# A change to a kernel

A Trainium2 kernel in Tile. Each change is traced through the code before it is run; then its result is given, and at the end why.

## The inputs

From the reference program:

~~~python
D_MODEL = 2048
BATCH = 1
SEQ = 256
DEPTH = 1
W_RWKV = D_MODEL // 4
HEAD_DIM_RWKV = 64
N_HEADS_RWKV = W_RWKV // HEAD_DIM_RWKV
LORA_DECAY = 64
LORA_ICLR = 64
LORA_VRES = 32
LORA_GATE = 128
RWKV_GN_EPS = 64e-5
W_GDN = D_MODEL // 4
HEAD_DIM_GDN = 128
N_HEADS_GDN = W_GDN // HEAD_DIM_GDN
CONV_WIDTH = 4
GDN_CHUNK = 64
W_DIFF = D_MODEL // 2
HEAD_DIM_DIFF = 64
N_HEADS_DIFF = W_DIFF // (2 * HEAD_DIM_DIFF)
Q_BLOCK = 128
RWKV_COLS = 3 * W_RWKV + LORA_DECAY + LORA_ICLR + LORA_GATE
GDN_COLS = 4 * W_GDN + 2 * N_HEADS_GDN
DIFF_COLS = 3 * W_DIFF
N_IN = RWKV_COLS + GDN_COLS + DIFF_COLS
MIX_WIDTH = W_RWKV + W_GDN + W_DIFF
FFN_HIDDEN = -(-8 * D_MODEL // (3 * 256)) * 256
NORM_EPS = 1e-6
kernel_name = "hybrid_rwkv7_gdn_diffattn_block"
_first_inputs = setup_inputs
_narrow_inputs = setup_inputs
~~~

The reference program's inputs, by name, type and shape:

~~~text
x: float32 [1, 256, 2048]
attn_norm_w: float32 [1, 2048]
w_in: float32 [1, 2048, 6920]
w_vres_a: float32 [0, 2048, 32]
mu_rwkv: float32 [1, 1792]
mu_vres: float32 [0, 32]
rwkv_w0: float32 [1, 512]
rwkv_w_lora_b: float32 [1, 64, 512]
rwkv_a0: float32 [1, 512]
rwkv_a_lora_b: float32 [1, 64, 512]
rwkv_g_lora_b: float32 [1, 128, 512]
rwkv_v0: float32 [0, 512]
rwkv_v_lora_b: float32 [0, 32, 512]
rwkv_k_k: float32 [1, 512]
rwkv_k_a: float32 [1, 512]
rwkv_r_k: float32 [1, 8, 64]
rwkv_ln_w: float32 [1, 512]
rwkv_ln_b: float32 [1, 512]
gdn_conv_w: float32 [1, 4, 1536]
gdn_A_log: float32 [1, 4]
gdn_dt_bias: float32 [1, 4]
gdn_norm_w: float32 [1, 128]
diff_q_norm_w: float32 [1, 64]
diff_k_norm_w: float32 [1, 64]
diff_lambda_q1: float32 [1, 64]
diff_lambda_k1: float32 [1, 64]
diff_lambda_q2: float32 [1, 64]
diff_lambda_k2: float32 [1, 64]
diff_subln_w: float32 [1, 128]
w_out: float32 [1, 2048, 2048]
ffn_norm_w: float32 [1, 2048]
w_ffn_in: float32 [1, 2048, 11264]
w_ffn_out: float32 [1, 5632, 2048]
~~~

## The kernel

This version passes the check below. Parts that the changes do not touch are left out, as marked.

~~~python
from contextlib import ExitStack
import numpy as np
import concourse.bass as bass
import concourse.tile as tile
from concourse import mybir
F32 = mybir.dt.float32
F32R = mybir.dt.float32r
AF = mybir.ActivationFunctionType
ALU = mybir.AluOpType
AX = mybir.AxisListType
PSUM = bass.MemoryType.PSUM
P = 128
T = 256
D = 2048
KT = D // P
H_RW, N_RW = 8, 64
H_G = 4
H_D = 8
FFN = 5632
NH = FFN // P
COL_RW = 0
COL_G = 1792
COL_D = 3848
EPS = 1e-6
GN_EPS = 64e-5
CDEC = float(np.exp(-0.5))
OSPLIT = 8
TOKB = 4
NORM_AT = 8
AY = 2
WARM = 5
AHEAD = 2
FIRST = 8
PARTS = (12, 8, 8, 8, 8)
SEVEN = (1, 3, 5)
START = ((0, 1), (1, 1)) + tuple((k, 2) for k in range(2, 16, 2))
SET_NLE = "natural_log_exp_and_others"
SET_SIG = "sigmoid_and_others"
SET_SILU = "silu_and_others"
VCOLS = {}
def _vec_layout():
    off = 0
    for name, n in (
        ("attn_w", 16), ("ffn_w", 16), ("mu", 14), ("w0", 4), ("a0", 4), ("k_k", 4), ("k_a", 4),
        ("r_k", 4), ("ln_w", 4), ("ln_b", 4), ("conv", 48), ("qn", 1), ("kn", 1), ("gn", 1),
        ("sub", 1), ("lq1", 1), ("lk1", 1), ("lq2", 1), ("lk2", 1), ("alog", 4), ("dtb", 4),
    ):
        VCOLS[name] = (off, n)
        off += n
    return off
NV = _vec_layout()
CCOLS = {}
def _constants():
    parts = []
    off = 0
    def add(name, a):
        nonlocal off
        CCOLS[name] = (off, a.shape[1])
        off += a.shape[1]
        parts.append(a.astype(np.float32))
# ... lines 61 to 73 left out
    add("eps", np.tile(np.array([[EPS, GN_EPS, np.log(P ** -0.5)]]), (P, 1)))
    return np.ascontiguousarray(np.concatenate(parts, 1))
CONST = _constants()
EYE32 = np.ascontiguousarray(np.tile(np.eye(32, dtype=np.float32).reshape(1, 32, 32), (64, 1, 1)))
class Queue:
    def __init__(self, tc, eng):
        self.tc, self.eng, self.on, self.last = tc, eng, False, None
    def __getattr__(self, name):
        call = getattr(self.eng, name)
        def queued(*a, **kw):
            r = call(*a, **kw)
            ins = getattr(r, "ins", r)
            if self.on:
                if self.last is not None:
                    self.tc.add_manual_dep(
                        ins, self.last.name,
                        mybir.DependencyInfo(mybir.DependencyClass.NoSync, mybir.DependencyReason.DATA),
                        reason="order of the source")
                self.last = ins
            return r
        return queued
class Acts:
    def __init__(self, tc, eng):
        self.tc, self.nc, self.eng = tc, tc.nc, eng
        self.cur, self.pre, self.members = None, None, []
    def _dep(self, frm, to):
        self.tc.add_manual_dep(
            frm, to.name,
            mybir.DependencyInfo(mybir.DependencyClass.NoSync, mybir.DependencyReason.DATA),
            reason="table window")
    def window(self, name):
        if name == self.cur:
            return
        ins = self.nc.scalar.preload_act_table_set(name)
        ins = getattr(ins, "ins", ins)
        for m in self.members:
            self._dep(ins, m)
        if self.pre is not None:
            self._dep(ins, self.pre)
        self.cur, self.pre, self.members = name, ins, []
    def __call__(self, out, in_, func, **kw):
        r = self.eng.activation(out, in_, func, **kw)
        i = getattr(r, "ins", r)
        self._dep(i, self.pre)
        self.members.append(i)
        return r
def trunk(tc, A, out, dbg=None):
    nc = tc.nc
    V, S, G, TE = Queue(tc, nc.vector), Queue(tc, nc.scalar), nc.gpsimd, Queue(tc, nc.tensor)
    act = Acts(tc, S)
    def show(name, ap):
        if dbg is not None:
            dbg(tc, name, ap)
    def pool(name, bufs=1, side="left", space=None):
        kw = {} if space is None else {"space": space}
        if space is None:
            kw["side"] = side
        cm = tc.tile_pool(name=name, bufs=bufs, **kw)
        return cm, cm.__enter__()
    def close(cm):
        cm.__exit__(None, None, None)
    cm_const, pc = pool("const")
# ... lines 136 to 139 left out
    def nm(s):
        uid[0] += 1
        return f"{s}_{uid[0]}"
    def mmbank():
        return mm_pool.tile([P, 512], F32, tag="mm", name=nm("mm"))
    def rwbank():
        return rw_ps.tile([P, 512], F32, tag="rw", name=nm("rw"))
    tog = [0, 0]
    def gdbank(i=None):
        if i is None:
            tog[1] ^= 1
            i = tog[1]
        return gd_ps.tile([P, 512], F32, tag=f"gd{i}", name=nm("gd"))
    def anybank():
        tog[0] ^= 1
        return rwbank() if tog[0] else gdbank()
    cst = pc.tile([P, CONST.shape[1]], F32, name="cst")
    vec = pc.tile([P, NV], F32, name="vec")
    def C(name):
        o, n = CCOLS[name]
        return cst[:, o:o + n]
    def vcol(name, j=0, n=1):
        o, _ = VCOLS[name]
        return vec[:, o + j:o + j + n]
    ident = C("ident")
    eps_c = C("eps")[:, 0:1]
    gneps_c = C("eps")[:, 1:2]
    lnsc_c = C("eps")[:, 2:3]
    drv = pc.tile([P, 64], F32, name="drv")
# ... lines 169 to 172 left out
    ones1 = pc.tile([P, P], F32R, name="ones1")
    rst = pc.tile([P, 12], F32, name="rst")
    rs1, lnr1, rsq64, ss2, rs2 = rst[:, 0:2], rst[:, 2:4], rst[:, 4:6], rst[:, 6:8], rst[:, 8:10]
    ssq = pc.tile([P, 8], F32, name="ssq")
    cm_raw, p_raw = pool("raw", 4)
    cm_hi, p_hi = pool("hi", 4)
    cm_lo, p_lo = pool("lo", 4)
    LA = 3
    units = []
    def unit(w, cols, k0, nk):
        wv = w.rearrange("(k p) c -> p k c", p=P)
        units.append(([wv[:, k0:k0 + nk, c:c + n] for c, n in cols], nk, [n for _, n in cols]))
        return len(units) - 1
    raws, staged = {}, {}
    state = {"fetched": 0, "next": 0}
    def fetch_upto(i):
        while state["fetched"] <= min(i, len(units) - 1):
# ... lines 190 to 192 left out
            if u < 2 * len(START):
                raw = p_x.tile([P, 1024], F32, tag="raw", name=nm("raw"), bufs=FIRST + 1)
            else:
                raw = p_raw.tile([P, 1024], F32, tag="raw", name=nm("raw"))
# ... lines 197 to 202 left out
    def stage_upto(i):
        fetch_upto(min(i + FIRST - LA, 2 * len(START) - 1))
        fetch_upto(i)
        while state["next"] <= min(i, len(units) - 1):
            u = state["next"]
            srcs, nk, ns = units[u]
            n = sum(ns)
            hi = p_hi.tile([P, 1024], F32R, tag="hi", name=nm("hi"))
            lo = p_lo.tile([P, 1024], F32R, tag="lo", name=nm("lo"))
            r, h, l = raws.pop(u), hi[:, :nk * n], lo[:, :nk * n]
            S.copy(h, r)
            V.tensor_tensor(l, r, h.bitcast(F32), op=ALU.subtract)
            staged[u] = (h.rearrange("p (k c) -> p k c", c=n), l.rearrange("p (k c) -> p k c", c=n))
            state["next"] += 1
    def take(u):
        stage_upto(u + LA)
        return staged.pop(u)
    w_in, w_out, w_fi, w_fo = A["w_in"], A["w_out"], A["w_ffn_in"], A["w_ffn_out"]
    def chunk(w, col, k0=0, k1=KT, koff=0):
        return [(unit(w, [(col, 512)], koff + k, 2), k, 2) for k in range(k0, k1, 2)]
    plan = {"rk": [], "lora": []}
# ... lines 224 to 226 left out
    for name, col in (("rr", 0), ("rv", 1024)):
        plan[name] = chunk(w_in, col)
    for i, name in ((3, "gz"), (0, "gq"), (1, "gk"), (2, "gv")):
        plan[name] = chunk(w_in, COL_G + 512 * i)
# ... lines 231 to 238 left out
    jobs = []
    def spawn(gen, steps=0):
        jobs.append(gen)
        for _ in range(steps):
            advance(gen)
        return gen
    def advance(gen):
        if gen not in jobs:
            return False
        try:
            next(gen)
            return True
        except StopIteration:
            jobs.remove(gen)
            return False
    def finish(gen):
        while gen in jobs:
            tick()
    def tick():
        for g in list(jobs):
            advance(g)
    def after(first, then):
        first, then = getattr(first, "ins", first), getattr(then, "ins", then)
        act._dep(then, first)
    def products(banks, ul, i, xs, n=512, parts=False):
        u, k0, nk = ul[i]
        wh, wl = take(u)
        if parts:
            seq = [(t, k, p_) for k in range(nk) for p_ in range(3) for t in range(2)]
        else:
            seq = [(t, k, p_) for t in range(2) for k in range(nk) for p_ in (0, 2, 1)]
        seen = [0, 0]
        for t, k, p_ in seq:
            seen[t] += 1
            xh, xl = xs(k0 + k)
            state["mm"] = TE.matmul(banks[t][:, 0:n], lhsT=(xl if p_ == 1 else xh)[:, t * P:(t + 1) * P],
                                    rhs=(wl if p_ == 2 else wh)[:, k, :], start=(i == 0 and seen[t] == 1),
                                    stop=(i == len(ul) - 1 and seen[t] == 3 * nk))
    def proj(ul, xs):
        banks = [mmbank(), mmbank()]
        for i in range(len(ul)):
            products(banks, ul, i, xs)
            tick()
        return banks
    def rsq(out_, in_, scale=1.0, bias=None, b2=None):
        act(out_, in_, AF.Ln, scale=scale, bias=eps_c[:in_.shape[0]] if bias is None else bias)
        if b2 is None:
            act(out_, out_, AF.Exp, scale=-0.5)
        else:
            act(out_, out_, AF.Exp, scale=-0.5, bias=b2)
    cm_hT, p_hT = pool("hT")
    hTh = p_hT.tile([P, KT, T], F32R, name="hTh")
    hTl = p_hT.tile([P, KT, T], F32R, name="hTl")
    cm_l, p_l = pool("lora")
    lora = p_l.tile([P, 512], F32, name="lora")
    glora = p_l.tile([P, 512], F32, name="glora")
    xs1 = p_l.tile([P, T], F32, name="xs1")
    def hx(k):
        return hTh[:, k, :], hTl[:, k, :]
# ... lines 298 to 302 left out
    for _ in range(WARM):
# ... lines 304 to 306 left out
    def load_x():
        xTs = {}
        def fetch_x(q):
            if q < len(START):
                k0, n = START[q]
                xTs[q] = p_x.tile([P, 2, T], F32, tag="xT", name=nm("xT"), bufs=FIRST // 2 + 1)
                (nc.sync if q else nc.scalar).dma_start(xTs[q][:, 0:n, :], xT_in[:, k0:k0 + n, :])
                fetch_upto(2 * q + 1)
        for q in range(FIRST // 2):
            fetch_x(q)
        for q, (k0, n) in enumerate(START):
            fetch_x(q + FIRST // 2)
            xT = xTs.pop(q)
            xsq = p_x.tile([P, 2, T], F32, tag="xsq", name=nm("xsq"), bufs=2)
            for j in range(n):
                k = k0 + j
                S.activation(hTh[:, k, :], xT[:, j, :], AF.Copy, scale=vcol("attn_w", k))
                V.scalar_tensor_tensor(hTl[:, k, :], xT[:, j, :], vcol("attn_w", k), hTh[:, k, :].bitcast(F32),
                                       op0=ALU.mult, op1=ALU.subtract)
            act(xsq[:, 0:n, :], xT[:, 0:n, :], AF.Square)
            for j in range(n):
# ... lines 328 to 332 left out
        nc.sync.dma_start(cst, A["const"])
        yield
        nc.sync.dma_start(lora[0:64, :], A["w_lora_b"])
        nc.sync.dma_start(lora[64:128, :], A["a_lora_b"])
        nc.sync.dma_start(glora, A["g_lora_b"])
    def first_norm():
        b = rwbank()
# ... lines 340 to 343 left out
        act(rs1, lnr1, AF.Exp, scale=-0.5)
        V.tensor_tensor(rsq64, rs1, rs1, op=ALU.mult)
# ... lines 346 to 376 left out
    sgx = prq.tile([P, T], F32, name="sgx")
    bon = prq.tile([P, 4, T], F32, name="bon")
    Yt = prq.tile([P, 2, 512], F32, name="Yt")
    gns = prq.tile([P, 2, 32], F32, name="gns")
    cm_rw, pr = pool("rwp")
    KKR = pr.tile([P, 4, 4, 2, 64], F32, name="KKR")
    AH = pr.tile([P, 4, 2, 4, 128], F32, name="AH")
    KBt = pr.tile([P, 3, 4, 128], F32, name="KBt")
    VU = pr.tile([P, 4, 8, 64], F32, name="VU")
    XT = pr.tile([P, 32, 64], F32, name="XT")
    Pm = pr.tile([P, 32, 32], F32, name="Pm")
# ... lines 388 to 391 left out
    Sbd = pr.tile([P, 4, 128], F32, name="Sbd")
    PC = pr.tile([P, 4, 4], F32, name="PC")
    stmp = pr.tile([P, 4, 64], F32, name="stmp")
    cm_re, pe = pool("rwe", side="right")
    rT = pe.tile([P, 4, T], F32, name="rT")
    kT = pe.tile([P, 4, T], F32, name="kT")
    vT = pe.tile([P, 4, T], F32, name="vT")
    cs = pe.tile([P, 4, T], F32, name="cs")
    Pr = pe.tile([P, 4, 4, 65], F32, name="Pr")
    Pi = pe.tile([P, 4, T], F32, name="Pi")
    aT = pe.tile([P, 4, T], F32, name="aT")
    kk = pe.tile([P, 4, T], F32, name="kk")
    tmp4 = pe.tile([P, 4, T], F32, name="tmp4")
    KB = pe.tile([P, 4, 4, 2, 64], F32, name="KB")
# ... lines 406 to 414 left out
    def tokens(banks, n=512):
        res = []
        for t in range(2):
            tk = p_tok.tile([P, 512], F32, tag="tok", name=nm("tok"), bufs=TOKB)
            S.activation(tk[:, 0:n], banks[t][:, 0:n], AF.Copy, scale=rs1[:, t:t + 1])
            res.append(tk)
        return res
    def turned(toks, i, bank):
        for j in range(2):
            for t in range(2):
                TE.transpose(bank[:, j * T + t * P:j * T + (t + 1) * P],
                             toks[t][:, (2 * i + j) * P:(2 * i + j + 1) * P], ident)
        return bank
    def shift_evac(bank, j, ct, dst):
        src = bank[:, j * T:(j + 1) * T]
        S.activation(dst, src, AF.Copy, scale=omu[:, ct:ct + 1])
        V.scalar_tensor_tensor(dst[:, 1:T], src[:, 0:T - 1], vcol("mu", ct), dst[:, 1:T],
                               op0=ALU.mult, op1=ALU.add)
    def v16(t):
        return t.rearrange("p a (c t) -> p (a c) t", t=64)
# ... lines 435 to 456 left out
    def fill_rw(scr):
        for bl in range(2):
            nc.scalar.dma_start(scr[32 * bl:32 * bl + 32].rearrange("c s t -> s c t"),
                                AHf[64 + 32 * bl:96 + 32 * bl, :, 64 + 32 * bl:96 + 32 * bl])
    def drain_rw(scr2):
        for bl in range(2):
            nc.scalar.dma_start(XT[64 + 32 * bl:96 + 32 * bl, :, 32 * bl:32 * bl + 32],
                                scr2[32 * bl:32 * bl + 32].rearrange("c s t -> s c t"))
# ... lines 465 to 487 left out
        act(Pi, cs, AF.Exp, scale=CDEC)
# ... lines 489 to 507 left out
    def rw_ka():
        for ct in range(4):
            V.tensor_scalar(tmp4[:, ct, :], aT[:, ct, :], vcol("k_a", ct), oka[:, ct:ct + 1],
                            op0=ALU.mult, op1=ALU.add)
        V.tensor_tensor(kT, kT, tmp4, op=ALU.mult)
        yield
        V.tensor_tensor(KBv[:, :, 0, :], v16(kT), v16(Pi), op=ALU.mult)
        V.tensor_tensor(aT, kk, aT, op=ALU.mult)
        yield
        V.tensor_tensor(KKRv[:, :, 1, :], v16(kk), PrV[:, :, 0:64], op=ALU.mult)
        V.scalar_tensor_tensor(KBv[:, :, 1, :], v16(aT), -1.0, v16(Pi), op0=ALU.mult, op1=ALU.mult)
# ... lines 519 to 571 left out
    def rw_recur():
# ... lines 573 to 590 left out
        def hh(par, hp):
            return 2 * hp + par
        def read(c, which, rows):
            b = rwbank()
            for hp in range(4):
                if c > 0:
                    TE.matmul(b[rows, hp * P:(hp + 1) * P], lhsT=KKR[:, hp, c, which, :], rhs=Sbd[:, hp, :],
                              start=(hp == 0), stop=False, skip_group_check=True)
            for h in range(8):
                TE.matmul(b[rows, h * 64:(h + 1) * 64], lhsT=AH[:, c, h % 2, h // 2, 64 * which:64 * which + 64],
                          rhs=VU[:, c, h, :], start=(c == 0 and h == 0), stop=True, skip_group_check=True)
            return b[rows, :]
        up = slice(64, 128)
        for c in range(4):
            yield
            b = read(c, 1, up)
            RH = pr.tile([P, 8, 64], F32, tag="RH", name=nm("RH"), bufs=1)
# ... lines 608 to 634 left out
    def await_(key):
        while key not in ready:
            yield
        return ready.pop(key)
    def rw_job():
        yield from rw_k((yield from await_("rk")))
        yield from rw_lora((yield from await_("lora")))
        yield from rw_ka()
        yield from rw_r((yield from await_("rr")))
        fs = spawn(forward_sub(64, fill_rw, drain_rw, Fa, Fx, Ft, 2))
        yield from rw_v((yield from await_("rv")))
        ready["rw_v"] = True
        while fs in jobs:
            yield
        yield from rw_recur()
# ... lines 650 to 660 left out
    qkv = pg.tile([P, 12, T], F32, name="qkv")
    zs = pg.tile([P, 2, 512], F32, name="zs")
# ... lines 663 to 666 left out
    def conv(toks, ct0):
        for i in range(2):
            yield
            b = turned(toks, i, gdbank())
            for j in range(2):
                ct = ct0 + 2 * i + j
                src = b[:, j * T:(j + 1) * T]
                acc = pg.tile([P, T], F32, tag="cacc", name=nm("cacc"), bufs=2)
# ... lines 675 to 685 left out
    mixh_a = p_mixrg.tile([P, 8, T], F32R, name="mixh_a")
    mixl_a = p_mixrg.tile([P, 8, T], F32R, name="mixl_a")
    cm_d, pd_ = pool("diff")
    cm_g2, pg2 = pool("gdn2", side="right")
    vtok = pg2.tile([P, 2, 4, 128], F32, name="vtok")
    NT = pg2.tile([P, 2, 4, 128], F32, name="NT")
    AT = pg2.tile([P, 2, 4, 128], F32, name="AT")
    ET = pg2.tile([P, 2, 4, 128], F32, name="ET")
    XG = pg2.tile([P, 8, 128], F32, name="XG")
    XN = pg2.tile([P, 8, 64], F32, name="XN")
    PG = pg2.tile([P, 8, 64], F32, name="PG")
    kdec = pg2.tile([P, 4, 128], F32, name="kdec")
    egc = pg2.tile([P, 4, 128], F32, name="egc")
    sm = pg2.tile([P, 8, 8], F32, name="sm")
    rso = pg2.tile([P, 2, 4], F32, name="rso")
    S1 = ET[:, 0, :, :]
    RG = ET[:, 1, :, :]
# ... lines 703 to 710 left out
    def rw_post():
        for t in range(2):
# ... lines 713 to 717 left out
            sq = p_mixrg.tile([P, 512], F32, tag="sq", name=nm("sq"), bufs=1)
# ... lines 719 to 723 left out
        for i in range(2):
            yield
            b = turned([Yt[:, t, :] for t in range(2)], i, rwbank())
            y2 = p_mixrg.tile([P, 512], F32, tag="y2", name=nm("y2"), bufs=1)
# ... lines 728 to 742 left out
    def gdn_front():
        V.tensor_tensor(ax, ab[:, :, 0:4], vcol("dtb", 0, 4).unsqueeze(1).to_broadcast([P, 2, 4]), op=ALU.add)
        act(ex, ax, AF.Abs)
        act(ex, ex, AF.Exp, scale=-1.0)
        act(ex, ex, AF.Ln, bias=1.0)
        V.scalar_tensor_tensor(sp, ax, 0.0, ex, op0=ALU.max, op1=ALU.add)
        V.tensor_tensor(gg, sp, negA.unsqueeze(1).to_broadcast([P, 2, 4]), op=ALU.mult)
        act(beta, ab[:, :, 4:8], AF.Exp, scale=-1.0)
        V.tensor_scalar(beta, beta, 1.0, None, op0=ALU.add)
        V.reciprocal(beta, beta)
        V.tensor_scalar(nbeta, beta, -1.0, None, op0=ALU.mult)
        def squares(i):
            sq = pg2.tile([P, 512], F32, tag="gsq", name=nm("gsq"), bufs=2)
            sqh = pg2.tile([P, 512], F32R, tag="gsqh", name=nm("gsqh"), bufs=1)
            sql = pg2.tile([P, 512], F32R, tag="gsql", name=nm("gsql"), bufs=1)
            act(sq, qkv[:, 2 * i:2 * i + 2, :].rearrange("p a t -> p (a t)"), AF.Square)
            S.copy(sqh, sq)
            V.tensor_tensor(sql, sq, sqh.bitcast(F32), op=ALU.subtract)
            return sq, sqh, sql
        def l2(i, sqs):
            sq, sqh, sql = sqs
            x2 = qkv[:, 2 * i:2 * i + 2, :].rearrange("p a t -> p (a t)")
            b = gdbank()
            TE.matmul(b, lhsT=ones1, rhs=sqh, start=True, stop=False)
            TE.matmul(b, lhsT=ones1, rhs=sql, start=False, stop=True)
            rsq(sq, b, b2=lnsc_c if i < 2 else None)
            V.tensor_tensor(x2, x2, sq, op=ALU.mult)
# ... lines 770 to 809 left out
        def fill_g(scr):
            for bl in range(4):
                r = slice(32 * bl, 32 * bl + 32)
                nc.scalar.dma_start(scr[8 * bl:8 * bl + 8].rearrange("c s t -> s c t"), NTf[r, :, r])
        def drain_g(scr2):
            for bl in range(4):
                r = slice(32 * bl, 32 * bl + 32)
                nc.scalar.dma_start(XG[r, :, r], scr2[8 * bl:8 * bl + 8].rearrange("c s t -> s c t"))
# ... lines 818 to 840 left out
    def gdn_final():
# ... lines 842 to 879 left out
        for c in range(2):
# ... lines 881 to 908 left out
            sq = pg2.tile([P, 512], F32, tag="gsq", name=nm("gsq"), bufs=2)
# ... lines 910 to 927 left out
    def diff_evac(j, banks, res):
        qns = []
        for t in range(2):
# ... lines 931 to 934 left out
            qn = p_tok.tile([P, 512], F32, tag="tok", name=nm("qn"), bufs=TOKB)
            ss = pd_.tile([P, 8], F32, tag="dss", name=nm("dss"), bufs=2)
# ... lines 937 to 953 left out
    def attention(g, qT, kT_, v_):
        for i in range(2):
            nk = 1 if i == 0 else 2
            W = nk * P
            mask = C("maskD")[:, P:2 * P] if i == 0 else C("maskD")
            s = [pdr.tile([P, 4, T], F32, tag=f"s{m}", name=nm("s"), bufs=1) for m in range(2)]
            st = pdr.tile([P, 2, 4, 4], F32, tag="st", name=nm("st"), bufs=2)
# ... lines 961 to 992 left out
            for k in range(nk):
# ... lines 994 to 996 left out
                pt = pdr.tile([P, 4, P], F32, tag=f"pt{k}", name=nm("pt"), bufs=1)
# ... lines 998 to 1005 left out
            on = pdr.tile([P, 4, P], F32, tag="on", name=nm("on"), bufs=1)
# ... lines 1007 to 1026 left out
    def load_x2():
        for n in range(4):
            for t in range(2):
                nc.sync.dma_start(x2[t][:, 512 * n:512 * (n + 1)], x_in[t][:, 512 * n:512 * (n + 1)])
                yield
    R = {}
    def side_job():
# ... lines 1034 to 1037 left out
        while rp in jobs:
# ... lines 1039 to 1042 left out
        x2 = [p_x2.tile([P, D], F32, name=f"xr{t}") for t in range(2)]
        p_x2.tile([P, 40], F32, name="gap")
        R["dr"], pdr = pool("diffr", side="right")
        mixh_d = pdr.tile([P, 8, T], F32R, name="mixh_d")
        mixl_d = pdr.tile([P, 8, T], F32R, name="mixl_d")
# ... lines 1048 to 1053 left out
    x2 = pdr = mixh_d = mixl_d = None
    sj = spawn(side_job(), 1)
    for g in range(2):
        ops = []
        for j in range(3):
            banks = proj(plan["d", g, j], hx)
            if j == 2:
                res = pd_.tile([P, 2, 512], F32, tag="dv", name=nm("dv"), bufs=2)
            else:
                res = pd_.tile([P, 4, T], F32, tag=f"dqk{j}", name=nm("dqk"), bufs=2)
# ... lines 1064 to 1066 left out
    def mixs(k):
        if k < 8:
            return mixh_a[:, k, :], mixl_a[:, k, :]
        return mixh_d[:, k - 8, :], mixl_d[:, k - 8, :]
    def until(key):
        while key not in ready:
            tick()
# ... lines 1074 to 1092 left out
    for key in ("oA", "oB"):
        if key == "oB":
            finish(sj)
        for n in range(4):
            banks = proj(plan[key, n], mixs)
            for t in range(2):
                o = x2[t][:, 512 * n:512 * (n + 1)]
                V.tensor_tensor(o, o, banks[t], op=ALU.add)
                if key == "oB":
                    junk = p_tok.tile([P, 512], F32, tag="tok", name=nm("junk"), bufs=TOKB)
# ... lines 1103 to 1106 left out
    act(rs2, ss2, AF.Ln, scale=1.0 / D, bias=eps_c)
    act(rs2, rs2, AF.Exp, scale=-0.5)
# ... lines 1109 to 1114 left out
    cm_f, pf = pool("ffn")
    act.window(SET_SILU)
    out_v = out.rearrange("(t p) d -> t p d", p=P)
    V.on = S.on = TE.on = True
    NS = len(SEVEN)
    sums_h = pf.tile([P, NS, 4, P], F32R, name="sums_h")
    sums_l = pf.tile([P, NS, 4, P], F32R, name="sums_l")
    dif_h = pf.tile([P, KT // 2 - NS, 2, P], F32R, name="dif_h")
    dif_l = pf.tile([P, KT // 2 - NS, 2, P], F32R, name="dif_l")
    wv_i = w_fi.rearrange("(k p) c -> p k c", p=P)
    wv_o = w_fo.rearrange("(k p) c -> p k c", p=P)
    queue = []
    def plan_in(c):
        ul = []
        for q in range(KT // 2):
            srcs = [[wv_i[:, k, c * 512:(c + 1) * 512], wv_i[:, k, FFN + c * 512:FFN + (c + 1) * 512]]
                    for k in (2 * q, 2 * q + 1)]
            queue.append(("S" if q in SEVEN else "N", srcs))
            ul.append((len(queue) - 1, q))
        return ul
    def plan_out(n, h0, nh):
        ul = []
        for k in range(0, nh, 2):
            queue.append(("P", [[wv_o[:, h0 + k + j, 512 * n:512 * (n + 1)] for j in range(2)]]))
            ul.append((len(queue) - 1, k))
        return ul
    work = []
    h0 = 0
    for pi, nh in enumerate(PARTS):
        ins_ = [None if h0 + c == 0 else plan_in((h0 + c) // 4) for c in range(0, nh, 4)]
        work.append((nh, ins_, [plan_out(n, h0, nh) for n in range(4)]))
        h0 += nh
    turn = {"raw": 0, "hi": 0, "lo": 0}
    homes = {"raw": (p_raw, F32, AHEAD), "hi": (p_hi, F32R, 4), "lo": (p_lo, F32R, 4)}
    def buf(kind):
        first, dt, more = homes[kind]
        turn[kind] += 1
        if turn[kind] % 2:
            return first.tile([P, 1024], dt, tag=kind, name=nm(kind))
        return pf.tile([P, 1024], dt, tag=kind, name=nm(kind), bufs=more)
    loaded, ready_w = {}, {}
    at = {"load": 0, "stage": 0}
    def load_upto(i):
        while at["load"] <= min(i, len(queue) - 1):
            tiles = []
            for two in queue[at["load"]][1]:
                r = buf("raw")
                for j, src in enumerate(two):
                    nc.sync.dma_start(r[:, 512 * j:512 * (j + 1)], src)
                tiles.append(r)
            loaded[at["load"]] = tiles
            at["load"] += 1
    def split(r, n=1024):
        h, l = buf("hi"), buf("lo")
        S.copy(h[:, 0:n], r[:, 0:n])
        return h, l, lambda: V.tensor_tensor(l[:, 0:n], r[:, 0:n], h[:, 0:n].bitcast(F32), op=ALU.subtract)
    def half(hl, j):
        return hl[0][:, 512 * j:512 * (j + 1)], hl[1][:, 512 * j:512 * (j + 1)]
    def stage(i):
        load_upto(i + 2)
        while at["stage"] <= min(i, len(queue) - 1):
            u = at["stage"]
            kind, r = queue[u][0], loaded.pop(u)
            if kind != "S":
                parts_ = [split(t) for t in r]
                for x in parts_:
                    x[2]()
                ready_w[u] = [half(x, j) for x in parts_ for j in range(2)]
            else:
                b11, b12 = r[0][:, 0:512], r[0][:, 512:1024]
                b22 = r[1][:, 512:1024]
                s1, s0 = split(r[1]), split(r[0], 512)
                ta = pf.tile([P, 1024], F32, tag="ta", name=nm("ta"), bufs=1)
                tb = pf.tile([P, 2, 512], F32, tag="tb", name=nm("tb"), bufs=1)
                V.tensor_tensor(ta[:, 0:512], b22, b12, op=ALU.subtract)
                V.tensor_tensor(ta[:, 512:1024], ta[:, 0:512], b11, op=ALU.add)
                s0[2]()
                s1[2]()
                sa = split(ta)
                V.tensor_tensor(tb, r[1].rearrange("p (a c) -> p a c", c=512),
                                ta[:, 512:1024].unsqueeze(1).to_broadcast([P, 2, 512]), op=ALU.subtract)
                sb = split(tb.rearrange("p a c -> p (a c)"))
                sa[2]()
                sb[2]()
                ready_w[u] = {"b11": half(s0, 0), "b21": half(s1, 0), "b22": half(s1, 1), "t3": half(sa, 0),
                              "t2": half(sa, 1), "t4": half(sb, 0), "t1": half(sb, 1)}
            at["stage"] += 1
    def triple(bank, a, w, start, stop):
        for n, (x, y) in enumerate(((a[0], w[0]), (a[0], w[1]), (a[1], w[0]))):
            TE.matmul(bank, lhsT=x, rhs=y, start=start and n == 0, stop=stop and n == 2)
    def tok_half(k, t):
        return hTh[:, k, t * P:(t + 1) * P], hTl[:, k, t * P:(t + 1) * P]
    def ext_job():
        for q in range(KT // 2):
            x = pf.tile([P, 1024], F32, tag="ta", name=nm("xa"), bufs=1)[:, 0:2 * T].rearrange("p (k t) -> p k t", t=T)
            s_ = pf.tile([P, 2, 512], F32, tag="tb", name=nm("xs"), bufs=1)[:, 0, :].rearrange("p (k t) -> p k t", t=P)
            V.tensor_tensor(x, hTh[:, 2 * q:2 * q + 2, :].bitcast(F32), hTl[:, 2 * q:2 * q + 2, :].bitcast(F32),
                            op=ALU.add)
            if q in SEVEN:
                i = SEVEN.index(q)
                a11, a21, a12, a22 = x[:, 0, 0:P], x[:, 0, P:T], x[:, 1, 0:P], x[:, 1, P:T]
                V.tensor_tensor(s_[:, 0, :], a21, a22, op=ALU.add)
                V.tensor_tensor(s_[:, 2, :], a11, a21, op=ALU.subtract)
                V.tensor_tensor(s_[:, 1, :], s_[:, 0, :], a11, op=ALU.subtract)
                V.tensor_tensor(s_[:, 3, :], a12, s_[:, 1, :], op=ALU.subtract)
                h_, l_ = sums_h[:, i], sums_l[:, i]
            else:
                i = [k for k in range(KT // 2) if k not in SEVEN].index(q)
                s_ = s_[:, 0:2, :]
                V.tensor_tensor(s_, x[:, :, 0:P], x[:, :, P:T], op=ALU.subtract)
                h_, l_ = dif_h[:, i], dif_l[:, i]
            S.copy(h_, s_)
            V.tensor_tensor(l_, s_, h_.bitcast(F32), op=ALU.subtract)
            yield
    def hid_cols(sgs, c):
        for i in range(2):
            yield
            b = gdbank(1)
            turned(sgs, i, b)
            h_ = hh_[:, 4 * c + 2 * i:4 * c + 2 * i + 2, :].rearrange("p a t -> p (a t)")
            l_ = hl_[:, 4 * c + 2 * i:4 * c + 2 * i + 2, :].rearrange("p a t -> p (a t)")
            S.copy(h_, b)
            V.tensor_tensor(l_, b, h_.bitcast(F32), op=ALU.subtract)
    def first_pair(ul):
        ug, uu = ul
        bg = proj(ug, hx)
        sgs = []
        for t in range(2):
            sg = pf.tile([P, 512], F32, tag=f"sg{t}", name=nm("sg"), bufs=1)
            act(sg, bg[t], AF.Silu, scale=rs2[:, t:t + 1])
            sgs.append(sg)
        banks = [mmbank(), mmbank()]
        for i in range(len(uu)):
            if i == len(uu) - 1:
                stage(0)
            products(banks, uu, i, hx)
            tick()
        for t in range(2):
            V.tensor_tensor(sgs[t], sgs[t], banks[t], op=ALU.mult)
        return sgs
    def pair(ul):
        p2, p5, p4, p3 = mmbank(), mmbank(), mmbank(), mmbank()
        p1, p6 = rwbank(), rwbank()
        p7 = gdbank(0)
        s_units = [q for _, q in ul if q in SEVEN]
        n_units = [q for _, q in ul if q not in SEVEN]
        for i, (u, q) in enumerate(ul):
            stage(u + 1)
            w = ready_w.pop(u)
            k0, k1 = 2 * q, 2 * q + 1
            first, last = i == 0, i == len(ul) - 1
            if q in SEVEN:
                e = SEVEN.index(q)
                s1, s2, s3, s4 = [(sums_h[:, e, j, :], sums_l[:, e, j, :]) for j in range(4)]
                f7, l7 = q == s_units[0], q == s_units[-1]
                triple(p1, tok_half(k0, 0), w["b11"], f7, l7)
                triple(p2, tok_half(k1, 0), w["b21"], first, last)
                triple(p3, s4, w["b22"], first, last)
                triple(p7, s3, w["t3"], f7, l7)
                triple(p6, s2, w["t2"], f7, l7)
                triple(p5, s1, w["t1"], first, last)
                triple(p4, tok_half(k1, 1), w["t4"], first, last)
            else:
                e = [k for k in range(KT // 2) if k not in SEVEN].index(q)
                for bank, a, col in ((p2, 0, 0), (p5, 1, 1), (p4, 1, 0), (p3, 2, 1)):
                    for j, k in enumerate((k0, k1)):
                        x = (dif_h[:, e, j, :], dif_l[:, e, j, :]) if a == 2 else tok_half(k, a)
                        triple(bank, x, w[2 * j + col], first and j == 0, last and j == 1)
            tick()
            if q == s_units[-1]:
                c11 = pf.tile([P, 512], F32, tag="sg0", name=nm("sg"), bufs=1)
                u2 = pf.tile([P, 512], F32, tag="u2", name=nm("u2"), bufs=1)
                u3 = pf.tile([P, 512], F32, tag="sg1", name=nm("sg"), bufs=1)
                S.copy(c11, p1)
                V.tensor_tensor(u2, c11, p6, op=ALU.add)
                V.tensor_tensor(u3, u2, p7, op=ALU.add)
        c22 = pf.tile([P, 512], F32, tag="c22", name=nm("c22"), bufs=1)
        V.tensor_tensor(c11, c11, p2, op=ALU.add)
        V.tensor_tensor(c22, u3, p5, op=ALU.add)
        V.tensor_tensor(u2, u2, p5, op=ALU.add)
        V.tensor_tensor(u3, u3, p4, op=ALU.add)
        V.tensor_tensor(u2, u2, p3, op=ALU.add)
        act(c11, c11, AF.Silu, scale=rs2[:, 0:1])
        act(u3, u3, AF.Silu, scale=rs2[:, 1:2])
        V.tensor_tensor(c11, c11, u2, op=ALU.mult)
        V.tensor_tensor(u3, u3, c22, op=ALU.mult)
        return [c11, u3]
    for pi, (nh, ins_, outs_) in enumerate(work):
        hh_ = pf.tile([P, PARTS[0], T], F32R, tag="hidh", name=nm("hidh"), bufs=1)
        hl_ = pf.tile([P, PARTS[0], T], F32R, tag="hidl", name=nm("hidl"), bufs=1)
        for c, ul in enumerate(ins_):
            if ul is None:
                ej = spawn(ext_job())
                sgs = first_pair(plan["first"])
                finish(ej)
            else:
                sgs = pair(ul)
            spawn(hid_cols(sgs, c))
        for n in range(4):
            banks = [mmbank(), mmbank()]
            ul = outs_[n]
            for i, (u, k0) in enumerate(ul):
                stage(u + 1)
                w = ready_w.pop(u)
                for t in range(2):
                    for j in range(2):
                        a = [h[:, k0 + j, t * P:(t + 1) * P] for h in (hh_, hl_)]
                        triple(banks[t], a, w[j], i == 0 and j == 0, i == len(ul) - 1 and j == 1)
                tick()
            for t in range(2):
                o = x2[t][:, 512 * n:512 * (n + 1)]
                V.scalar_tensor_tensor(o, banks[t], rs2[:, t:t + 1], o, op0=ALU.mult, op1=ALU.add)
                if pi == len(work) - 1:
                    nc.scalar.dma_start(out_v[t][:, 512 * n:512 * (n + 1)], o)
    for cm in (cm_f, R["x2"], cm_hT, cm_lo, cm_hi, cm_raw, cm_gdp, cm_rwp, cm_mm, cm_const):
        close(cm)
def _lay(inputs):
    f = {k: np.asarray(v) for k, v in inputs.items()}
    def cols(a):
        return np.ascontiguousarray(a).reshape(-1, P).T
    def pad64(a):
        return np.concatenate([a.reshape(-1), np.zeros(64, a.dtype)]).reshape(P, 1)
    parts = {
        "attn_w": cols(f["attn_norm_w"][0]), "ffn_w": cols(f["ffn_norm_w"][0]),
        "mu": cols(f["mu_rwkv"][0]), "w0": cols(f["rwkv_w0"][0]), "a0": cols(f["rwkv_a0"][0]),
        "k_k": cols(f["rwkv_k_k"][0]), "k_a": cols(f["rwkv_k_a"][0]),
        "r_k": cols(f["rwkv_r_k"][0].reshape(-1)), "ln_w": cols(f["rwkv_ln_w"][0]),
        "ln_b": cols(f["rwkv_ln_b"][0]),
        "conv": f["gdn_conv_w"][0].reshape(4, 12, P).transpose(2, 1, 0).reshape(P, 48),
        "qn": np.tile(f["diff_q_norm_w"][0], 2).reshape(P, 1),
        "kn": np.tile(f["diff_k_norm_w"][0], 2).reshape(P, 1),
        "gn": f["gdn_norm_w"][0].reshape(P, 1), "sub": f["diff_subln_w"][0].reshape(P, 1),
        "lq1": pad64(f["diff_lambda_q1"][0]), "lk1": pad64(f["diff_lambda_k1"][0]),
        "lq2": pad64(f["diff_lambda_q2"][0]), "lk2": pad64(f["diff_lambda_k2"][0]),
        "alog": np.tile(f["gdn_A_log"][0].reshape(1, 4), (P, 1)),
        "dtb": np.tile(f["gdn_dt_bias"][0].reshape(1, 4), (P, 1)),
    }
    vecs = np.ascontiguousarray(np.concatenate([parts[n] for n in VCOLS], 1))
    return {
        "x": f["x"][0], "xT": f["x"][0].T, "w_in": f["w_in"][0], "w_out": f["w_out"][0], "w_ffn_in": f["w_ffn_in"][0],
        "w_ffn_out": f["w_ffn_out"][0], "w_lora_b": f["rwkv_w_lora_b"][0],
        "a_lora_b": f["rwkv_a_lora_b"][0], "g_lora_b": f["rwkv_g_lora_b"][0],
        "vecs": vecs, "const": CONST, "eye32": EYE32,
    }
def kernel(**inputs):
# ... lines 1360 to 1363 left out
    for name, a in _lay(inputs).items():
        a = np.ascontiguousarray(a)
        arrays[f"in_{name}"] = a
        aps[name] = nc.dram_tensor(f"in_{name}", a.shape, mybir.dt.from_np(a.dtype), kind="ExternalInput").ap()
    out = nc.dram_tensor("out_0", (T, D), F32, kind="ExternalOutput").ap()
# ... lines 1369 to 1373 left out
~~~

## The check

Each version is built for the chip and then run in the instruction-level simulator with its race detector on. The run must end, and the outputs must be finite and agree with the reference within bounds. A version can fail by a data race, a semaphore race, a deadlock, NaN or inf, wrong values, a read of memory that it has not written, or a refusal by the build. The simulator fills memory that was never written with NaN and refuses most reads of bytes that still belong to an earlier tile. Tile gives a tile its slot at its first write; tiles of one tag take their slots in the order in which the code first writes them, while other ready work may be reordered; a deadlock over slots is found when the kernel is built.

## Change 1, to the kernel above

~~~diff
--- before.py
+++ after.py
@@ -29,10 +29,10 @@
 NORM_AT = 8
 AY = 2
 WARM = 5
-AHEAD = 2
+TILES = {"raw": 1, "hi": 4, "lo": 4}
 FIRST = 8
-PARTS = (12, 8, 8, 8, 8)
-SEVEN = (1, 3, 5)
+GROUPS = (1, 2, 2, 2, 2, 2)
+SEVEN = (0, 2, 4, 6)
 START = ((0, 1), (1, 1)) + tuple((k, 2) for k in range(2, 16, 2))
 SET_NLE = "natural_log_exp_and_others"
 SET_SIG = "sigmoid_and_others"
@@ -153,18 +153,14 @@
     def anybank():
         tog[0] ^= 1
         return rwbank() if tog[0] else gdbank()
-    cst = pc.tile([P, CONST.shape[1]], F32, name="cst")
+    ident = pc.tile([P, P], F32, name="ident")
     vec = pc.tile([P, NV], F32, name="vec")
     def C(name):
         o, n = CCOLS[name]
-        return cst[:, o:o + n]
+        return cst[:, o - P:o - P + n]
     def vcol(name, j=0, n=1):
         o, _ = VCOLS[name]
         return vec[:, o + j:o + j + n]
-    ident = C("ident")
-    eps_c = C("eps")[:, 0:1]
-    gneps_c = C("eps")[:, 1:2]
-    lnsc_c = C("eps")[:, 2:3]
     drv = pc.tile([P, 64], F32, name="drv")
     omu, oka, qw8, sw8, nlam, negA = (drv[:, 0:14], drv[:, 14:18], drv[:, 18:19], drv[:, 19:20],
                                       drv[:, 20:21], drv[:, 21:25])
@@ -293,6 +289,10 @@
     lora = p_l.tile([P, 512], F32, name="lora")
     glora = p_l.tile([P, 512], F32, name="glora")
     xs1 = p_l.tile([P, T], F32, name="xs1")
+    cst = p_l.tile([P, CONST.shape[1] - P], F32, name="cst")
+    eps_c = C("eps")[:, 0:1]
+    gneps_c = C("eps")[:, 1:2]
+    lnsc_c = C("eps")[:, 2:3]
     def hx(k):
         return hTh[:, k, :], hTl[:, k, :]
     cm_x, p_x = pool("xp", side="right")
@@ -330,7 +330,8 @@
                 stage_upto(2 * q + 1)
             if q:
                 yield
-        nc.sync.dma_start(cst, A["const"])
+        nc.sync.dma_start(cst, A["const"][:, P:])
+        nc.sync.dma_start(ident, A["const"][:, 0:P])
         yield
         nc.sync.dma_start(lora[0:64, :], A["w_lora_b"])
         nc.sync.dma_start(lora[64:128, :], A["a_lora_b"])
@@ -1138,24 +1139,33 @@
             queue.append(("P", [[wv_o[:, h0 + k + j, 512 * n:512 * (n + 1)] for j in range(2)]]))
             ul.append((len(queue) - 1, k))
         return ul
-    work = []
-    h0 = 0
-    for pi, nh in enumerate(PARTS):
-        ins_ = [None if h0 + c == 0 else plan_in((h0 + c) // 4) for c in range(0, nh, 4)]
-        work.append((nh, ins_, [plan_out(n, h0, nh) for n in range(4)]))
-        h0 += nh
+    seq = []
+    c0 = 0
+    for gi, ng in enumerate(GROUPS):
+        for j in range(ng):
+            seq.append(("in", gi, j, None if c0 + j == 0 else plan_in(c0 + j)))
+            if gi:
+                before = GROUPS[gi - 1]
+                for n in range(4 * j // ng, 4 * (j + 1) // ng):
+                    seq.append(("out", gi - 1, n, plan_out(n, 4 * (c0 - before), 4 * before)))
+        c0 += ng
+    for n in range(4):
+        seq.append(("out", gi, n, plan_out(n, 4 * (c0 - ng), 4 * ng)))
     turn = {"raw": 0, "hi": 0, "lo": 0}
-    homes = {"raw": (p_raw, F32, AHEAD), "hi": (p_hi, F32R, 4), "lo": (p_lo, F32R, 4)}
+    homes = {"raw": (p_raw, F32), "hi": (p_hi, F32R), "lo": (p_lo, F32R)}
     def buf(kind):
-        first, dt, more = homes[kind]
+        first, dt = homes[kind]
+        i = turn[kind] % (4 + TILES[kind])
         turn[kind] += 1
-        if turn[kind] % 2:
+        if i < 4:
             return first.tile([P, 1024], dt, tag=kind, name=nm(kind))
-        return pf.tile([P, 1024], dt, tag=kind, name=nm(kind), bufs=more)
+        return pf.tile([P, 1024], dt, tag=kind, name=nm(kind), bufs=TILES[kind])
     loaded, ready_w = {}, {}
-    at = {"load": 0, "stage": 0}
-    def load_upto(i):
-        while at["load"] <= min(i, len(queue) - 1):
+    at = {"load": 0, "stage": 0, "raw": 0, "cooked": 0, "used": 0}
+    def need(u):
+        return {"P": 1, "N": 2, "S": 4}[queue[u][0]]
+    def load():
+        while at["load"] < len(queue) and at["raw"] + len(queue[at["load"]][1]) <= 4 + TILES["raw"]:
             tiles = []
             for two in queue[at["load"]][1]:
                 r = buf("raw")
@@ -1164,41 +1174,50 @@
                 tiles.append(r)
             loaded[at["load"]] = tiles
             at["load"] += 1
+            at["raw"] += len(tiles)
+    def take_f(u):
+        while at["stage"] < len(queue) and (at["stage"] <= u or
+                                            at["cooked"] + need(at["stage"]) - at["used"] <= 4 + TILES["hi"]):
+            stage_one()
+        at["used"] += need(u)
+        return ready_w.pop(u)
     def split(r, n=1024):
         h, l = buf("hi"), buf("lo")
         S.copy(h[:, 0:n], r[:, 0:n])
         return h, l, lambda: V.tensor_tensor(l[:, 0:n], r[:, 0:n], h[:, 0:n].bitcast(F32), op=ALU.subtract)
     def half(hl, j):
         return hl[0][:, 512 * j:512 * (j + 1)], hl[1][:, 512 * j:512 * (j + 1)]
-    def stage(i):
-        load_upto(i + 2)
-        while at["stage"] <= min(i, len(queue) - 1):
-            u = at["stage"]
-            kind, r = queue[u][0], loaded.pop(u)
-            if kind != "S":
-                parts_ = [split(t) for t in r]
-                for x in parts_:
-                    x[2]()
-                ready_w[u] = [half(x, j) for x in parts_ for j in range(2)]
-            else:
-                b11, b12 = r[0][:, 0:512], r[0][:, 512:1024]
-                b22 = r[1][:, 512:1024]
-                s1, s0 = split(r[1]), split(r[0], 512)
-                ta = pf.tile([P, 1024], F32, tag="ta", name=nm("ta"), bufs=1)
-                tb = pf.tile([P, 2, 512], F32, tag="tb", name=nm("tb"), bufs=1)
-                V.tensor_tensor(ta[:, 0:512], b22, b12, op=ALU.subtract)
-                V.tensor_tensor(ta[:, 512:1024], ta[:, 0:512], b11, op=ALU.add)
-                s0[2]()
-                s1[2]()
-                sa = split(ta)
-                V.tensor_tensor(tb, r[1].rearrange("p (a c) -> p a c", c=512),
-                                ta[:, 512:1024].unsqueeze(1).to_broadcast([P, 2, 512]), op=ALU.subtract)
-                sb = split(tb.rearrange("p a c -> p (a c)"))
-                sa[2]()
-                sb[2]()
-                ready_w[u] = {"b11": half(s0, 0), "b21": half(s1, 0), "b22": half(s1, 1), "t3": half(sa, 0),
-                              "t2": half(sa, 1), "t4": half(sb, 0), "t1": half(sb, 1)}
-            at["stage"] += 1
+    def stage_one():
+        load()
+        u = at["stage"]
+        kind, r = queue[u][0], loaded.pop(u)
+        if kind != "S":
+            parts_ = [split(t) for t in r]
+            for x in parts_:
+                x[2]()
+            ready_w[u] = [half(x, j) for x in parts_ for j in range(2)]
+        else:
+            b11, b12 = r[0][:, 0:512], r[0][:, 512:1024]
+            b22 = r[1][:, 512:1024]
+            s0, s1 = split(r[0], 512), split(r[1])
+            ta = pf.tile([P, 1024], F32, tag="ta", name=nm("ta"), bufs=1)
+            tb = pf.tile([P, 2, 512], F32, tag="tb", name=nm("tb"), bufs=1)
+            V.tensor_tensor(ta[:, 0:512], b22, b12, op=ALU.subtract)
+            V.tensor_tensor(ta[:, 512:1024], ta[:, 0:512], b11, op=ALU.add)
+            s0[2]()
+            s1[2]()
+            sa = split(ta)
+            V.tensor_tensor(tb, r[1].rearrange("p (a c) -> p a c", c=512),
+                            ta[:, 512:1024].unsqueeze(1).to_broadcast([P, 2, 512]), op=ALU.subtract)
+            sb = split(tb.rearrange("p a c -> p (a c)"))
+            sa[2]()
+            sb[2]()
+            ready_w[u] = {"b11": half(s0, 0), "b21": half(s1, 0), "b22": half(s1, 1), "t3": half(sa, 0),
+                          "t2": half(sa, 1), "t4": half(sb, 0), "t1": half(sb, 1)}
+        at["stage"] += 1
+        at["raw"] -= len(r)
+        at["cooked"] += need(u)
+        load()
     def triple(bank, a, w, start, stop):
         for n, (x, y) in enumerate(((a[0], w[0]), (a[0], w[1]), (a[1], w[0]))):
             TE.matmul(bank, lhsT=x, rhs=y, start=start and n == 0, stop=stop and n == 2)
@@ -1223,16 +1242,18 @@
                 s_ = s_[:, 0:2, :]
                 V.tensor_tensor(s_, x[:, :, 0:P], x[:, :, P:T], op=ALU.subtract)
                 h_, l_ = dif_h[:, i], dif_l[:, i]
+            yield
             S.copy(h_, s_)
             V.tensor_tensor(l_, s_, h_.bitcast(F32), op=ALU.subtract)
             yield
-    def hid_cols(sgs, c):
+    def hid_cols(ab_, hid, c):
+        for x, y in ab_:
+            V.tensor_tensor(x, x, y, op=ALU.mult)
         for i in range(2):
             yield
             b = gdbank(1)
-            turned(sgs, i, b)
-            h_ = hh_[:, 4 * c + 2 * i:4 * c + 2 * i + 2, :].rearrange("p a t -> p (a t)")
-            l_ = hl_[:, 4 * c + 2 * i:4 * c + 2 * i + 2, :].rearrange("p a t -> p (a t)")
+            turned([x for x, _ in ab_], i, b)
+            h_, l_ = [t[:, 4 * c + 2 * i:4 * c + 2 * i + 2, :].rearrange("p a t -> p (a t)") for t in hid]
             S.copy(h_, b)
             V.tensor_tensor(l_, b, h_.bitcast(F32), op=ALU.subtract)
     def first_pair(ul):
@@ -1246,21 +1267,17 @@
         banks = [mmbank(), mmbank()]
         for i in range(len(uu)):
             if i == len(uu) - 1:
-                stage(0)
+                stage_one()
             products(banks, uu, i, hx)
             tick()
-        for t in range(2):
-            V.tensor_tensor(sgs[t], sgs[t], banks[t], op=ALU.mult)
-        return sgs
+        return list(zip(sgs, banks))
     def pair(ul):
-        p2, p5, p4, p3 = mmbank(), mmbank(), mmbank(), mmbank()
+        p2, p3, p5, p4 = mmbank(), mmbank(), mmbank(), mmbank()
         p1, p6 = rwbank(), rwbank()
         p7 = gdbank(0)
         s_units = [q for _, q in ul if q in SEVEN]
-        n_units = [q for _, q in ul if q not in SEVEN]
         for i, (u, q) in enumerate(ul):
-            stage(u + 1)
-            w = ready_w.pop(u)
+            w = take_f(u)
             k0, k1 = 2 * q, 2 * q + 1
             first, last = i == 0, i == len(ul) - 1
             if q in SEVEN:
@@ -1276,7 +1293,7 @@
                 triple(p4, tok_half(k1, 1), w["t4"], first, last)
             else:
                 e = [k for k in range(KT // 2) if k not in SEVEN].index(q)
-                for bank, a, col in ((p2, 0, 0), (p5, 1, 1), (p4, 1, 0), (p3, 2, 1)):
+                for bank, a, col in ((p2, 0, 0), (p3, 2, 1), (p5, 1, 1), (p4, 1, 0)):
                     for j, k in enumerate((k0, k1)):
                         x = (dif_h[:, e, j, :], dif_l[:, e, j, :]) if a == 2 else tok_half(k, a)
                         triple(bank, x, w[2 * j + col], first and j == 0, last and j == 1)
@@ -1290,42 +1307,40 @@
                 V.tensor_tensor(u3, u2, p7, op=ALU.add)
         c22 = pf.tile([P, 512], F32, tag="c22", name=nm("c22"), bufs=1)
         V.tensor_tensor(c11, c11, p2, op=ALU.add)
+        V.tensor_tensor(u2, u2, p3, op=ALU.add)
+        act(c11, c11, AF.Silu, scale=rs2[:, 0:1])
         V.tensor_tensor(c22, u3, p5, op=ALU.add)
         V.tensor_tensor(u2, u2, p5, op=ALU.add)
         V.tensor_tensor(u3, u3, p4, op=ALU.add)
-        V.tensor_tensor(u2, u2, p3, op=ALU.add)
-        act(c11, c11, AF.Silu, scale=rs2[:, 0:1])
         act(u3, u3, AF.Silu, scale=rs2[:, 1:2])
-        V.tensor_tensor(c11, c11, u2, op=ALU.mult)
-        V.tensor_tensor(u3, u3, c22, op=ALU.mult)
-        return [c11, u3]
-    for pi, (nh, ins_, outs_) in enumerate(work):
-        hh_ = pf.tile([P, PARTS[0], T], F32R, tag="hidh", name=nm("hidh"), bufs=1)
-        hl_ = pf.tile([P, PARTS[0], T], F32R, tag="hidl", name=nm("hidl"), bufs=1)
-        for c, ul in enumerate(ins_):
+        return [(c11, u2), (u3, c22)]
+    hids = []
+    for what, gi, j, ul in seq:
+        if what == "in":
+            if j == 0:
+                hids.append([pf.tile([P, 8, T], F32R, tag=tag, name=nm(tag), bufs=2) for tag in ("hidh", "hidl")])
             if ul is None:
                 ej = spawn(ext_job())
-                sgs = first_pair(plan["first"])
+                ab_ = first_pair(plan["first"])
                 finish(ej)
             else:
-                sgs = pair(ul)
-            spawn(hid_cols(sgs, c))
-        for n in range(4):
+                ab_ = pair(ul)
+            spawn(hid_cols(ab_, hids[gi], j))
+        else:
+            hh_, hl_ = hids[gi]
             banks = [mmbank(), mmbank()]
-            ul = outs_[n]
             for i, (u, k0) in enumerate(ul):
-                stage(u + 1)
-                w = ready_w.pop(u)
+                w = take_f(u)
                 for t in range(2):
-                    for j in range(2):
-                        a = [h[:, k0 + j, t * P:(t + 1) * P] for h in (hh_, hl_)]
-                        triple(banks[t], a, w[j], i == 0 and j == 0, i == len(ul) - 1 and j == 1)
+                    for jj in range(2):
+                        a = [h[:, k0 + jj, t * P:(t + 1) * P] for h in (hh_, hl_)]
+                        triple(banks[t], a, w[jj], i == 0 and jj == 0, i == len(ul) - 1 and jj == 1)
                 tick()
             for t in range(2):
-                o = x2[t][:, 512 * n:512 * (n + 1)]
+                o = x2[t][:, 512 * j:512 * (j + 1)]
                 V.scalar_tensor_tensor(o, banks[t], rs2[:, t:t + 1], o, op0=ALU.mult, op1=ALU.add)
-                if pi == len(work) - 1:
-                    nc.scalar.dma_start(out_v[t][:, 512 * n:512 * (n + 1)], o)
+                if gi == len(GROUPS) - 1:
+                    nc.scalar.dma_start(out_v[t][:, 512 * j:512 * (j + 1)], o)
     for cm in (cm_f, R["x2"], cm_hT, cm_lo, cm_hi, cm_raw, cm_gdp, cm_rwp, cm_mm, cm_const):
         close(cm)
 def _lay(inputs):
~~~

### Trace

1. The hunks in order.
- Constants: `AHEAD` becomes `TILES`, `PARTS` becomes `GROUPS`, and `SEVEN` goes from (1,3,5) to (0,2,4,6).
- `ident` is its own tile in `pc`. `cst` moves to `p_l` without its first P columns, `C` subtracts P, and `eps_c`, `gneps_c`, `lnsc_c` are defined later. Two DMAs load `cst` and `ident`.
- The `work` list becomes `seq`, with "out" items interleaved into the next group.
- `buf` rotates over 4 + `TILES` tiles. `load`, `take_f` and `stage_one` replace `load_upto` and `stage`, with counters `raw`, `cooked`, `used`.
- The "S" branch splits `s0` before `s1`.
- `ext_job` gets a second `yield`, between the writes of `s_` and its reads (tags `ta`, `tb`).
- `hid_cols` does the product itself. `first_pair` calls `stage_one()`. `pair` changes bank order and returns pairs.
- The main loop walks `seq`, with `hidh`/`hidl` of 8 blocks at `bufs=2`.

2. Plan counts. GROUPS sums to 11 chunks, and 11·4 = 44 = `NH`. For gi=1 (ng=2, c0=1, before=1), j=0 gives n in 0..1 and j=1 gives n in 2..3, with `plan_out(n, 0, 4)`. For gi=2 (c0=3, before=2), h0 = 4 and nh = 8. At the tail, c0=11 and ng=2, so h0 = 36 and nh = 8. All 44 hidden blocks are covered once per n. The inner `jj` does not shadow the output index `j`. These indices close.

3. Is the operand table legal with four sevens? `NS`=4, so `sums_h` has index 0..3 and `dif_h` has KT//2−4 = 4 entries for q = 1,3,5,7. In `pair`, p1, p6, p7 start on q=0 and stop on q=6. p2, p3, p4, p5 start at i=0 (an S unit) and stop at i=7 (an N unit, j=1). The start and stop flags close.

4. SBUF bytes in the FFN phase, per partition.
- `p_raw`, `p_hi`, `p_lo`: 3·16384 = 49152.
- `hTh`, `hTl`: 32768.
- x2: 2·8192+160 = 16544.
- pf: sums 16384, dif 8192, hid 2·2·8192 = 32768, raw 4096, hi and lo 32768, ta and tb 8192, sg0/sg1/u2/c22 8192; together 110592.
- const: ident 512, vec 138·4 = 552, drv 256, ones1 512, rst 48, ssq 32; together 1912.

The sum is 210968, against about 208 KiB = 212992. Roughly 2 KB is left before padding. This assumes `p_l` is closed by then; that close is not printed, though `cm_l` is absent from the final close list. No refusal follows from the printed lines.

5. Who writes `ident` and `cst`? Both are written by DMA in `load_x`. The column order depends on `_constants`, partly left out, so whether ident is the first P columns is not shown. The last printed use of `eps_c` is the `rs2` Ln, before `cm_f`. Nothing here decides a failure.

6. Does loading always make progress? `load` admits units while raw + len ≤ 5. With raw = 0 any unit of 1 or 2 tiles fits, so `loaded.pop(u)` finds its unit. After two S/N units raw = 4, and a third pair waits until `at["raw"] -= len(r)`. This holds.

7. First `stage_one()`, in `first_pair` at i == len(uu)−1. Unit 0 comes from `plan_in(1)`, q = 0, and 0 is in the new SEVEN, so its kind is "S". It used to be "N", which touched neither `ta` nor `tb`. It takes four hi tiles, all with rotation index below 4, so all from `p_hi` (4 slots). The fourth, `sb`, needs the slot of the last first-pair unit, whose matmuls are issued afterwards by `products`. Is that a cycle? Those matmuls read tiles staged three units earlier and wait for neither `sb` nor anything after it on V or S. TE finishes them and the slot comes free. No cycle on hi/lo.

8. The same unit writes `ta` and `tb`, both `bufs=1`, which `ext_job` also uses. Where is `ext_job` at that moment? It is spawned with 0 steps just before `first_pair`. `proj(ug, hx)` ticks once per unit. The plan lines are omitted, but `[P, 1024]` tiles at n=512 hold two k-blocks, so the 16 blocks form 8 units by `chunk`. That is 8 ticks. The `uu` loop ticks for i = 0..6 before `stage_one()` at i = 7, giving 7 more. The total is 15 advances.

9. Run the generator by hand.
- Advance 1: q=0 writes `x` and `s_`, then stops at the new yield.
- Advance 2: q=0 emits `S.copy(h_, s_)` and the `l_` subtraction, then yields.
- Advance 3: q=1 writes. Advance 8: q=3 reads.
- Advance 15: q=7 writes `x` (tag ta) and `s_` (tag tb), then stops at the new yield. Its two reads of `s_` are not emitted yet.

Before the change each advance covered a whole q, so eight advances ended the job well before this point.

10. `stage_one()` now emits for unit 0. `ta` needs q=7's `x` slot; all accesses of `x` are V operations already issued, so that frees. Then `V.tensor_tensor(tb, r[1]...)` is the first write of the new `tb`. The only slot of tag `tb` belongs to q=7's `s_`, which is released only after all its accessors. Two of them, `S.copy(h_, s_)` and `V.tensor_tensor(l_, s_, ...)`, are emitted at advance 16, in the tick following `products` for i = 7.

11. Could the scheduler move those two reads ahead of the new `tb` write? `V.on = S.on = TE.on = True` is set before this phase, and `Queue` adds a manual dependency from every instruction to its predecessor on that engine. So the `l_` subtraction on V must follow the `tb` write, while the `tb` write needs the slot that this subtraction releases. That is a cycle. A second one runs through ScalarE: `split(tb...)` issues `S.copy` of `tb`, and q=7's `S.copy(h_, s_)` is chained behind it. `finish(ej)` comes later still and breaks nothing.

12. Could a different tick count escape? An even count would park the job at a harmless yield. The count is 8+7 = 15 for this loop; the printed `take` and `products` add no tick, and other jobs in `jobs` do not change how often `ej` advances. The cycle therefore stands on every schedule.

13. Remaining places. `hid_cols` runs its multiplies at its first advance, after the next `pair` or output has requested banks. The mm banks it reads may be reallocated by tag, and the reader would then sit behind later V work. With four mm requests in `pair` that ordering is delicate, but the mm pool size is unseen and the point comes after the cycle above. `hidh` at `bufs=2` holds the current and previous groups, which fits the interleaving.

14. Weighing. The `tb` slot cycle is certain from the printed lines and is found when the kernel is built, before any simulated access. Space and the unseen close of `p_l` are only possible faults. The forecast is a deadlock over the single `tb` slot, between `ext_job` paused at q=7 and the first S unit staged in `first_pair`.

Verdict before the run: it deadlocks (chance of passing: 3 in 100).

### Result

The version deadlocked.

~~~text
DeadlockException: Deadlock detected!
Tile raw_852_5041 (needed by I-5042, InstDMACopy from kernel.py::1173) is waiting for a slot of tag 'raw' of pool 'ffn' (bufs=1); all of that tag's slots are held by raw_824_4951.
Tile tb_819_4937 (needed by I-4945, InstTensorTensor from kernel.py::84) is waiting for a slot of tag 'tb' of pool 'ffn' (bufs=1); all of that tag's slots are held by xs_809_4915.
Tile raw_839_4988 (needed by I-4989, InstDMACopy from kernel.py::1173) is waiting for a slot of tag 'raw' of pool 'raw' (bufs=4); all of that tag's slots are held by raw_811_4921, raw_812_4924, raw_813_4927, raw_825_4954.
If the tiles on a line above must be live at the same time, raise bufs= for their tag or give some of them another tag.
  line 1384, in kernel: with tile.TileContext(nc) as tc:
~~~

## Trying a fix

Step 11 already found this: `tb_819` (I-4945) waits for the one `tb` slot, held by `xs_809`, `ext_job`'s paused q=7 `s_`. The `raw_852` and `raw_839` lines are queued behind it. `ext_job` must end before `stage_one()` in `first_pair`; its new `yield` may stay.

~~~diff
--- before.py
+++ after.py
@@ -1268,4 +1268,5 @@
         for i in range(len(uu)):
             if i == len(uu) - 1:
+                finish(ej)
                 stage_one()
             products(banks, uu, i, hx)
~~~

`finish(ej)` emits q=7's two reads of `s_` ahead of the new `tb` write, so queue order and slot order agree; the later `finish(ej)` finds nothing. No tile is added. The fourth hi tile still waits for the last `products`, which needs no later V or S work. In the tail, `hid_cols` writes blocks 4 to 7 just before their reads. The unseen mm pool size and the unprinted uses of `cst` remain the main risks. Chance of passing: 88 in 100.

The patched version passed the check.

The run confirms that emitting q=7's two reads before `stage_one()` breaks the wait and that no second fault lay behind it; the patched version was not run on a chip. The patch cures the fault. It keeps the new `yield` and gives up only the spacing of those last reads across the final `products`. Moving `stage_one()` one unit earlier, to an even count of 14 ticks, would also serve by the code. A new tag for `s_` would take 4096 bytes as the tile stands, more than the 2024 that step 4's count leaves. The try's remark on the tail is wrong: `seq` puts two output items of the group before between the last `pair` and the tail, and `hid_cols` writes blocks 4 to 7 during the first of them, not just before their reads.

## Why change 1 failed

The deciding rule comes from the code: with `bufs=1`, a tile's first write waits for every accessor of the tile that holds the slot, and `Queue` puts an accessor emitted later behind that very write. Before the change unit 0 was "N", which touches neither `ta` nor `tb`, and a single `yield` per q ended the job earlier. The build stops while ordering, so no program exists.

The trace in hindsight. Steps 8 to 11 decided it, and they hold. The recounted numbers stand: 138 vector columns, 210968 bytes, 44 hidden blocks, 8+7 ticks. The count of 8 units per plan rested on the left-out "first" plan, and the result supports it. Step 13's doubt about mm banks does not appear among the waits listed; the patched version keeps the same `hid_cols` and passed, so it was no fault. The patched version has the same tiles, so its pass settles step 4's space doubt too.

To carry over. When a `yield` is put between a write and the reads of a pooled tile, count the ticks up to the user of its tag that needs the same slot (with `bufs=1`, the next one), and check whether source-order chaining places the pending reads behind that user's first write.
